# A change to a kernel

A Trainium2 kernel in raw Bass. Each change is traced through the code before it is run; then its result is given, and at the end why.

## The inputs

From the reference program:

~~~python
D_MODEL = 1024
BATCH = 1
SEQ = 512
DEPTH = 2
DEC_BATCH = 8
DEC_SEQ = 16
PAST_LEN = 128
CHUNK = 64
N_META = 16
QBLOCK = 128
EPS = 1e-6
H_A = 8
HD_A = 64
DA = H_A * 2 * HD_A
H_B = 8
Q_LORA = 768
KV_LORA = 256
NOPE_B = 64
ROPE_B = 32
V_B = 64
ROPE_THETA = 10000.0
NUM_BUCKETS = 32
MAX_DISTANCE = 128
D_FF = 2816
CONV_W = 3
IN_SPLITS = (DA, 2 * DA, 3 * DA, 3 * DA + Q_LORA, 3 * DA + Q_LORA + KV_LORA + ROPE_B,
             3 * DA + Q_LORA + KV_LORA + ROPE_B + D_MODEL)
N_IN = 3 * DA + Q_LORA + KV_LORA + ROPE_B + 2 * D_MODEL
kernel_name = "hybrid_diffattn_mla_convffn_stream_step"
_drawn_inputs = setup_inputs
def setup_inputs(seed: int = 0) -> dict:
    key = jax.random.key(seed)
    ks = jax.random.split(key, 28)
    f32 = jnp.float32
    def nrm(k, shape, scale=1.0):
        return jax.random.normal(k, shape, f32) * scale
    def gain(k, shape):
        return 1.0 + 0.05 * jax.random.normal(k, shape, f32)
    return {
        "x_prompt": nrm(ks[0], (BATCH, SEQ, D_MODEL)),
        "x_sample": nrm(ks[1], (DEC_BATCH, DEC_SEQ, D_MODEL)),
        "cache_a_k": nrm(ks[2], (DEPTH, DEC_BATCH, PAST_LEN, H_A, 2 * HD_A)),
        "cache_a_v": nrm(ks[3], (DEPTH, DEC_BATCH, PAST_LEN, H_A, 2 * HD_A)),
        "cache_b_ckv": nrm(ks[4], (DEPTH, DEC_BATCH, PAST_LEN, KV_LORA)),
        "cache_b_krope": nrm(ks[5], (DEPTH, DEC_BATCH, PAST_LEN, ROPE_B)),
        "state_ffn_conv": nrm(ks[6], (DEPTH, DEC_BATCH, CONV_W - 1, 2 * D_FF)),
        "meta_tokens": nrm(ks[7], (N_META, D_MODEL)),
        "rel_bias_table": nrm(ks[8], (NUM_BUCKETS, H_A), 0.5),
        "norm_mix_g": gain(ks[9], (DEPTH, D_MODEL)),
        "w_in": nrm(ks[10], (DEPTH, D_MODEL, N_IN), D_MODEL ** -0.5),
        "a_lambda": nrm(ks[11], (DEPTH, 4, HD_A), 0.1),
        "a_subln_g": gain(ks[12], (DEPTH, 2 * HD_A)),
        "b_q_norm_g": gain(ks[13], (DEPTH, Q_LORA)),
        "w_b_uq": nrm(ks[14], (DEPTH, Q_LORA, H_B, NOPE_B + ROPE_B), Q_LORA ** -0.5),
        "b_kv_norm_g": gain(ks[15], (DEPTH, KV_LORA)),
        "w_b_ukv": nrm(ks[16], (DEPTH, KV_LORA, H_B, NOPE_B + V_B), KV_LORA ** -0.5),
        "w_a_br": nrm(ks[17], (DEPTH, DA, D_MODEL), DA ** -0.5),
        "w_b_br": nrm(ks[18], (DEPTH, H_B * V_B, D_MODEL), (H_B * V_B) ** -0.5),
        "w_out": nrm(ks[19], (DEPTH, D_MODEL, D_MODEL), D_MODEL ** -0.5),
        "norm_ffn_g": gain(ks[20], (DEPTH, D_MODEL)),
        "w_up": nrm(ks[21], (DEPTH, D_MODEL, 2 * D_FF), D_MODEL ** -0.5),
        "conv_w": nrm(ks[22], (DEPTH, CONV_W, 2 * D_FF), CONV_W ** -0.5),
        "conv_b": nrm(ks[23], (DEPTH, 2 * D_FF), 0.02),
        "w_down": nrm(ks[24], (DEPTH, D_FF, D_MODEL), D_FF ** -0.5),
        "final_norm_g": gain(ks[25], (D_MODEL,)),
    }
def setup_inputs(seed=0):
    import zlib
    import numpy as np
    out = dict(_drawn_inputs(seed))
    spreads = {}
    factors = {'b_q_norm_g': 8.0, 'conv_b': 2.748}
    for name, (base, spread) in spreads.items():
        noise = np.random.default_rng([zlib.crc32(name.encode()), seed]).standard_normal(out[name].shape)
        drawn = base * np.exp(spread * noise) if base else spread * noise
        out[name] = __import__('jax').numpy.asarray(drawn.astype(out[name].dtype))
    for name, factor in factors.items():
        out[name] = (out[name] * factor).astype(out[name].dtype)
    return out
~~~

## The kernel

This version passes the check below. Parts that the changes do not touch are left out, as marked.

~~~python
import math
from contextlib import ExitStack
import numpy as np
import concourse.bass as bass
from concourse import mybir
from concourse.alu_op_type import AluOpType as ALU
F32 = mybir.dt.float32
F32R = mybir.dt.float32r
ACT = mybir.ActivationFunctionType
AX = mybir.AxisListType.X
ds = bass.ds
P = 128
D = 1024
KD = D // P
DEPTH = 2
SEQ, META, STREAMS, DEC, PAST = 512, 16, 8, 16, 128
CHUNK = 64
H, HD = 8, 64
Q_LORA, KV_LORA, NOPE, ROPE, VB = 768, 256, 64, 32, 64
# ... lines 20 to 24 left out
PM = META + SEQ
T = PM + STREAMS * DEC
HALF = T // 2
NEW = PM
QT = SEQ // P
SKEYS = PAST + META + DEC
REL = PM + P - 1
# ... lines 32 to 37 left out
COL_KR = COL_CKV + KV_LORA
COL_GA = COL_KR + ROPE
COL_GB = COL_GA + D
# ... lines 41 to 46 left out
B_V = B_K + KD
B_MIX = B_V + KD
# ... lines 49 to 59 left out
TILES = [(0, META)] + [(META + P * t, P) for t in range(QT)] + [(NEW, P)]
# ... lines 61 to 73 left out
UW = 2 + PM + STREAMS * (2 + DEC)
CW = UW - 2
def build(nc, x_prompt, x_sample, cache_a_k, cache_a_v, cache_b_ckv, cache_b_krope, state_ffn_conv,
# ... lines 77 to 82 left out
    with ctx:
        base = (nc.sbuf_base + 31) // 32 * 32
        room = nc.sbuf_usable_end - base
        at = [0]
# ... lines 87 to 96 left out
        def run(start, *what):
            out = []
            for name, shape, *dt in what:
                out.append(place(name, shape, start, *dt))
                start += (4 * int(np.prod(shape[1:])) + 31) // 32 * 32
            return out
        hT = keep("hT", [P, KD, T])
        hn_hi = keep("hn_hi", [P, KD, T], F32R)
        hn_lo = keep("hn_lo", [P, KD, T], F32R)
# ... lines 106 to 143 left out
        ckv_tok, = run(ZX, ("ckv_tok", [P, len(TILES), KV_LORA + ROPE]))
        mla_eT, = run(names["ukT"][0], ("mla_eT", [P, 2, QT + 1, P]))
        mla_vs, = run(names["mla_eT"][1], ("mla_vs", [P, 2, QT + 1, VB]))
        assert names["mla_vs"][1] <= names["ukT"][1]
        mla_qs, = run(names["uk"][0], ("mla_qs", [P, 2, SEQ]))
        c_past, kr_past, c_mn = run(ZX, ("c_past", [P, 4, KV_LORA]), ("kr_past", [P, 4, ROPE]), ("c_mn", [P, KV_LORA]))
        c_keyT, kr_keyT, qa_s, qpe_s, c_e, c_eT, c_eT2 = run(
            names["kbT"][0], ("c_keyT", [P, KC, SKEYS]), ("kr_keyT", [P, SKEYS]), ("qa_s", [P, KC, P]),
            ("qpe_s", [P, P]), ("c_e", [P, SKEYS]), ("c_eT", [P, P]), ("c_eT2", [P, P]))
        qT, kT = run(R1, ("qT", [P, KD, T]), ("kT", [P, KD, T]))
        oa_hi, oa_lo = run(R1, ("oa_hi", [P, KD, T], F32R), ("oa_lo", [P, KD, T], F32R))
        ob_hi, ob_lo, v_tok, v_meta, oT_new = run(
            Z, ("ob_hi", [P, 4, T], F32R), ("ob_lo", [P, 4, T], F32R), ("v_tok", [P, QT, D]),
# ... lines 157 to 167 stand in the diff
            ZW, ("d_s", [P, 2, 2, PM]), ("d_bias", [P, 2, PM]), ("d_qs", [P, 2, SEQ]),
            ("d_eT", [P, 2, QT + 1, P]), ("d_ks", [P, 2, PM]))
        o_stage, = run(names["d_qs"][0], ("o_stage", [P, 2, SEQ]))
        on_sq, on_rstd, on_t = run(ZW, ("on_sq", [P, H, P + META]), ("on_rstd", [P, H, P + META]),
                                   ("on_t", [P, H, P + META]))
        m_hi, m_lo, gate, mixed = run(
            names["ob_lo"][1], ("m_hi", [P, KD, T], F32R), ("m_lo", [P, KD, T], F32R),
            ("gate", [P, 2, T]), ("mixed", [P, 2, T]))
        s_hi, s_lo = run(R1, ("s_hi", [P, KD, T], F32R), ("s_lo", [P, KD, T], F32R))
        ZF = names["lam_rows"][1]
        up, conv, gsig, prod, act32, st_inT, st_in, st_out, st_rows = run(
# ... lines 179 to 181 left out
        yT, = run(R1, ("yT", [P, KD, T]))
        y_tok, = run(ZF, ("y_tok", [P, len(TILES), D]))
        line_dram = nc.dram_tensor("bias_line_dram", (H, P, REL), F32, kind="Internal").ap()
        toeplitz = bass.AP(line_dram.tensor, P - 1, [[P * REL, H], [REL - 1, P], [1, PM]])
        acc = ctx.enter_context(nc.psum_tensor("acc", [P, 2, 2, 512], F32))
        tp = ctx.enter_context(nc.psum_tensor("tp", [P, 2, 512], F32))
        tq = ctx.enter_context(nc.psum_tensor("tq", [P, 2, 512], F32))
        tpt = [x[:, :, :].rearrange("p a (b n) -> p (a b) n", n=P) for x in (tp, tq)]
        def accs(slot, rows=slice(0, P)):
            return acc[rows, slot, :, 0:HALF]
        def halves(ap):
            return ap.rearrange("p (c n) -> p c n", c=2)
        def one(ap):
            return ap.rearrange("p o n -> p (o n)")
# ... lines 196 to 199 left out
        raw_loaded, hi_done, w_split, block_done, acc_free = (
            sems(n) for n in ("raw_loaded", "hi_done", "w_split", "block_done", "acc_free"))
        past_wait = sem("past_wait")
# ... lines 203 to 222 left out
        cs = {n: sem(f"cs_{n}") for n in ("turned", "keys", "staged", "scores", "max", "exp", "p",
# ... lines 224 to 226 left out
        stage_ready, kv_turned, tok_ready, tok_stored, k_copied, v_copied = (
            sems(n) for n in ("stage_ready", "kv_turned", "tok_ready", "tok_stored", "k_copied", "v_copied"))
        dk_loaded, dv_loaded = sems("dk_loaded"), sems("dv_loaded")
        dn = {n: sem(f"dn_{n}") for n in ("turned", "keys_lo", "keys_hi", "staged", "scores", "max", "exp", "mix",
# ... lines 231 to 236 left out
        gate_ready, gate_used, m_done = sem("gate_ready"), sem("gate_used"), sem("m_done")
# ... lines 238 to 243 left out
        y_ready, y_turned, y_tok_done, y_stored = (
            sem(n) for n in ("y_ready", "y_turned", "y_tok_done", "y_stored"))
# ... lines 246 to 258 left out
        def _(e):
# ... lines 260 to 265 left out
            w_in_v = w_in.rearrange("l (k p) n -> l p k n", p=P)
# ... lines 267 to 269 left out
            a_br_v = w_a_br.rearrange("l (k p) n -> l p k n", p=P)
            b_br_v = w_b_br.rearrange("l (k p) n -> l p k n", p=P)
# ... lines 272 to 278 left out
            def load(l, b, i, nk, src):
                slot = free(l, b, i)
                e.dma_start(w_raw[:, slot, 0:nk, :], src).then_inc(raw_loaded[slot], 48)
            ak = cache_a_k.rearrange("l s t h e -> l s t (h e)")
            av = cache_a_v.rearrange("l s t h e -> l s t (h e)")
            avp = a_v_prompt.rearrange("l b t h e -> l (b t) (h e)")
            avs = a_v_sample.rearrange("l s q h e -> l s q (h e)")
            with e.Fori(0, DEPTH) as l:
# ... lines 287 to 289 left out
                for dst, src in (
# ... lines 291 to 300 left out
                    e.dma_start(dst, src).then_inc(par_loaded, 16)
                def columns(b0, pairs, src, first=0):
                    with e.Fori(first, pairs) as i:
                        for j in range(2):
                            nk, ap = src(i * 2 + j, j)
# ... lines 306 to 310 left out
                e.dma_start(w_raw[:, slot, :, 0:96], w_in_v[l][:, :, COL_KR - 64:COL_KR + ROPE]).then_inc(raw_loaded[slot], 16)
                e.dma_start(w_raw[:, slot, :, 96:112], w_in_v[l][:, :, COL_KR + 16:COL_KR + 32]).then_inc(raw_loaded[slot], 16)
                e.dma_start(w_raw[:, slot, :, 112:128], w_in_v[l][:, :, COL_KR:COL_KR + 16]).then_inc(raw_loaded[slot], 16)
# ... lines 314 to 336 left out
                        e.dma_start(kr_past[:, two, :], cache_b_krope[l][ds(i * 4 + 2 * half, 2)].rearrange("s t r -> t s r")).then_inc(cs_loaded[half], 16)
                        for k in (2 * half, 2 * half + 1):
                            e.dma_start(c_mn[32 * k + META:32 * k + 2 * META, :], b_ckv_sample[l][ds(i * 4 + k, 1)].rearrange("o t r -> (o t) r")).then_inc(cs_loaded[half], 16)
                load(l, B_Q + 1, 0, KD, qkv(1))
# ... lines 341 to 348 stand in the diff
                    for k in range(4):
                        n = i * 4 + k
                        x = k % 2
                        if k < 2:
# ... lines 353 to 355 left out
                        e.sem_inc(past_wait, 1)
                        e.dma_start(k_past[:, x, :], ak[l][ds(n, 1)].rearrange("o t n -> (o t) n")).then_inc(dk_loaded[x], 16)
                        if k < 2:
                            e.wait_ge(dn["out"], l * STREAMS + i * (3 + k))
# ... lines 360 to 372 stand in the diff
                    mix_block(0, *divmod(jn, 4))
                with e.Fori(1, KD // 2) as i:
                    for jn in range(8):
                        mix_block(i, *divmod(jn, 4))
                columns(B_OUT, KD // 2, lambda t, j: (KD, out_v[l][:, :, ds(t * P, P)]))
                for g, (f0, n) in enumerate(GROUPS):
                    with e.Fori(0, n) as i:
# ... lines 380 to 389 stand in the diff
            def block_ready(l, b, i):
                slot = b % 2
                n = b // 2 + i
                e.wait_ge(w_split[slot], uses(l, slot, n + 1))
                e.wait_ge(acc_free[slot], uses(l, slot, n))
                e.sem_inc(past_wait, 1)
                return slot
            def product(slot, k, nk, x_hi, x_lo):
# ... lines 398 to 401 left out
                for c in range(2):
                    cols = slice(c * HALF, (c + 1) * HALF)
                    last = mm(acc[:, slot, c, 0:HALF], w_lo[:, slot, k, :], x_hi[:, k, cols], start=False, stop=(k == nk - 1))
# ... lines 405 to 428 left out
            def prompt_attention(kind, l, keys, qs, maps, sc, eT):
                a = att[kind]
                def scores(i2, u, first=False):
# ... lines 432 to 436 left out
                    e.wait_ge(a["max"], l * H * QT if first else step - 1 if maps == 1 or i in (1, 2) else step)
# ... lines 438 to 445 left out
                    last.then_inc(a["scores"], 1)
# ... lines 447 to 505 left out
            with e.Fori(0, DEPTH) as l:
# ... lines 507 to 526 left out
                for t, (c0, n) in enumerate(TILES):
                    dst = (tp, tq)[t % 2]
# ... lines 529 to 605 left out
                def latent_values(step, k, past):
# ... lines 607 to 610 left out
                    for c in range(KC):
                        dst = tq[:, 0, c * P:(c + 1) * P]
# ... lines 613 to 649 left out
                def tile_turned(i, j):
# ... lines 651 to 655 left out
                    last.then_inc(kv_turned[j], 1)
# ... lines 657 to 666 left out
                for s in range(2):
                    e.wait_ge(acc_free[s], uses(l, s, (B_MIX - s + 1) // 2))
# ... lines 669 to 678 left out
                def new_scores(step, k0, k1):
                    e.wait_ge(dn["staged"], step + 1)
# ... lines 681 to 684 left out
                    last.then_inc(dn["scores"], 1)
# ... lines 686 to 695 left out
                def past_values(step, i, k):
                    e.wait_ge(dv_loaded[k % 2], l * (48 * STREAMS // 2) + i * 96 + (48 * (k // 2) + 48))
# ... lines 698 to 743 left out
                def outputs_turned(i, j, first=False):
                    n = l * H + i * 2 + j
                    e.wait_ge(os_ready, n + 1)
                    e.wait_ge(oa_done, n if first and j == 0 else n - 1)
# ... lines 748 to 751 left out
                for j in range(2):
                    outputs_turned(0, j, first=True)
                with e.Fori(1, H // 2) as i:
                    for j in range(2):
                        outputs_turned(i, j)
# ... lines 757 to 764 stand in the diff
                for j in range(2):
                    mix_tile(0, j, first=(j == 0))
                with e.Fori(1, KD // 2) as i:
                    for j in range(2):
                        mix_tile(i, j)
                e.wait_ge(m_done, l * KD + KD)
                e.sem_inc(past_wait, 1)
                job(l, B_OUT, KD // 2, KD, m_hi, m_lo)
# ... lines 773 to 810 left out
            for t, (c0, n) in enumerate(TILES):
                if t == 0:
                    continue
                if t >= 3:
                    e.wait_ge(y_tok_done, t - 2)
# ... lines 816 to 819 left out
        def _(e):
            act = e.activation
            def split(l, b, i=0):
                slot, n = b % 2, b // 2 + i
                e.wait_ge(raw_loaded[slot], 48 * uses(l, slot, n + 1))
                e.wait_ge(block_done[slot], uses(l, slot, n))
                e.sem_inc(past_wait, 1)
                act(w_hi[:, slot], w_raw[:, slot], ACT.Copy).then_inc(hi_done[slot], 1)
            def arrived(l, b, i=0):
                slot = b % 2
                e.wait_ge(block_done[slot], uses(l, slot, b // 2 + i + 1))
                e.sem_inc(past_wait, 1)
                return slot
# ... lines 833 to 838 left out
            def root(index, slot, width):
# ... lines 840 to 842 left out
                act(halves(rstd[:, slot]), tq[:, :, 0:HALF], ACT.Sqrt, scale=1.0 / width, bias=eps[:, 0:1]).then_inc(rms_ready, 1)
# ... lines 844 to 897 left out
            with e.Fori(0, DEPTH) as l:
# ... lines 899 to 942 left out
                for pr in range(H // 2):
                    e.wait_ge(kb_mm, l * (H // 2) + pr + 1)
                    e.sem_inc(past_wait, 1)
                    act(halves(kbT[0:NOPE, 2 * pr, :]), acc[0:NOPE, pr % 2, :, 0:PM // 2], ACT.Copy).then_inc(kb_even, 1)
                for t in range(QT + 1):
                    e.wait_ge(vb_mm, l * (QT + 1) + t + 1)
                    e.sem_inc(past_wait, 1)
                    dst = vb_meta[:] if t == 0 else vb_tok[:, t - 1, :]
                    act(dst, acc[0:TILES[t][1], t % 2, 0, :], ACT.Copy).then_inc(vb_done, 1)
# ... lines 952 to 966 left out
                with e.Fori(0, STREAMS // 4) as i:
                    for k in range(5):
                        n = l * STREAMS + i * 4 + k
                        step = l * (STREAMS + 1) + i * 4 + k
                        if k < 4:
                            e.wait_ge(cs["turned"], n + 1)
                            e.wait_ge(cs["scores"], step)
                            e.sem_inc(past_wait, 1)
                            act(c_keyT[:, :, 0:PAST], tp[:, 0, 0:2 * P].rearrange("p (k n) -> p k n", k=KC), ACT.Copy)
                            act(kr_keyT[64:96, 0:PAST], tp[0:ROPE, 0, 2 * P:3 * P], ACT.Copy).then_inc(cs["keys"], 1)
# ... lines 977 to 985 left out
                act(ob_hi[:, :, META:NEW], obT[:], ACT.Copy).then_inc(ob_hi_done, 1)
                job(l, B_Q, KD // 2, lambda t, s: act(halves(one(qT[:, ds(t, 1), :])), accs(s), ACT.Copy).then_inc(acc_free[s], 1))
                def staged(what, i, j):
# ... lines 989 to 991 left out
                    e.wait_ge(kv_turned[j], n)
                    e.wait_ge(k_copied[j], l * (KD // 2) + (KD // 2 if what else i))
                    e.sem_inc(past_wait, 1)
                    act(halves(stage[:, j]), accs(s), ACT.Copy).then_inc(acc_free[s], 1)
                    e.drain().then_inc(stage_ready[j], 1)
                def stored(what, i, j):
# ... lines 998 to 1002 left out
                    e.wait_ge(kv_turned[j], n + 1)
                    e.wait_ge(tok_stored[j], n * 48)
# ... lines 1005 to 1007 left out
                    act(tok_out[:, j, 1:, :], tpt[j][:, 1:len(TILES), :], ACT.Copy).then_inc(tok_ready[j], 1)
                    e.wait_ge(tok_ready[j], n + 1)
                    e.sem_inc(past_wait, 1)
                    e.dma_start(outp_v[l][0:META, ds(h, 1), :].rearrange("p o e -> p (o e)"), tok_out[0:META, j, 0, :]).then_inc(tok_stored[j], 16)
                    e.dma_start(outp_v[l][META:, ds(h, 1), :].rearrange("(t p) o e -> p t (o e)", p=P), tok_out[:, j, 1:1 + QT, :]).then_inc(tok_stored[j], 16)
                    e.dma_start(outs_v[l][:, ds(h, 1), :].rearrange("p o e -> p (o e)"), tok_out[:, j, 1 + QT, :]).then_inc(tok_stored[j], 16)
# ... lines 1014 to 1031 left out
                def new_turned(step, n, k, past):
# ... lines 1033 to 1036 left out
                    if past:
                        act(pdT[:].rearrange("p g n -> p (g n)"), tq[:, 0, 0:P], ACT.Copy)
                    act(pdT2[32 * k:32 * k + rows, k % 2].rearrange("p g n -> p (g n)"), tq[0:rows, 0, P:2 * P], ACT.Copy).then_inc(dn["pT"], 1)
                with e.Fori(0, STREAMS // 4) as i:
                    for k in range(5):
                        step = l * (STREAMS + 1) + i * 4 + k
                        if k < 4:
                            e.wait_ge(dn["turned"], l * STREAMS + i * 4 + k + 1)
                            e.wait_ge(dn["scores"], step)
                            e.sem_inc(past_wait, 1)
                            act(keyT[:, 0:4, 0:PAST], tpt[0][:, 0:4, :], ACT.Copy).then_inc(dn["keys_lo"], 1)
                        if k:
                            new_turned(step - 1, i * 4 + k - 1, k - 1, True)
                        if k < 4:
                            new_exp(step, SKEYS)
# ... lines 1052 to 1057 stand in the diff
                act(on_sq[:], oT_new[:], ACT.Square).then_inc(on_squared, 1)
                e.wait_ge(on_summed, l + 1)
                e.sem_inc(past_wait, 1)
                rv = on_rstd[:].rearrange("p h n -> p (h n)")
                for c in range(3):
                    last = act(rv[:, c * 384:(c + 1) * 384], acc[:, c // 2, c % 2, 0:384], ACT.Sqrt, scale=1.0 / P, bias=eps[:, 0:1])
                last.then_inc(on_rms, 1)
                with e.Fori(0, H // 2) as i:
                    for j in range(2):
                        n = l * H + i * 2 + j
# ... lines 1068 to 1089 stand in the diff
                e.wait_ge(st_turned, l + 1)
                e.sem_inc(past_wait, 1)
                act(st_inT[:], tp[:].rearrange("p a n -> p (a n)")[:, 0:STREAMS * 2 * 2 * FT], ACT.Copy).then_inc(st_ready, 1)
                def up_rows(x, ag, b, i):
                    sl = arrived(l, b, i)
                    act(up[:, x, ag, 2:2 + HALF], acc[:, sl, 0, 0:HALF], ACT.Copy)
                    act(up[:, x, ag, 2 + HALF:2 + PM], acc[:, sl, 1, 0:PM - HALF], ACT.Copy)
                    act(up[:, x, ag, 2 + PM:].rearrange("p (s w) -> p s w", w=18)[:, :, 2:], acc[:, sl, 1, PM - HALF:HALF].rearrange("p (s w) -> p s w", w=DEC), ACT.Copy).then_inc(acc_free[sl], 1)
                def gate_side(g, f0, t, x):
# ... lines 1099 to 1102 left out
                    act(gsig[:, 0:CW], conv[:, 1, 0:CW], ACT.Sigmoid).then_inc(gsig_done, 1)
# ... lines 1104 to 1141 left out
            for t in range(1, len(TILES)):
                e.wait_ge(y_turned, t)
                act(y_tok[:, t, :].rearrange("p (k n) -> p k n", k=KD), tpt[t % 2][:, :, :], ACT.Copy).then_inc(y_tok_done, 1)
            e.wait_ge(so_stored, DEPTH * 64)
            e.wait_ge(ckv_stored, DEPTH * 96)
            for j in range(2):
                e.wait_ge(tok_stored[j], DEPTH * KD * 48)
        @block.vector
        def _(e):
            stt, tt, ts, copy = e.scalar_tensor_tensor, e.tensor_tensor, e.tensor_scalar, e.tensor_copy
            def split(l, b, i=0):
                slot, n = b % 2, b // 2 + i
                e.wait_ge(hi_done[slot], uses(l, slot, n + 1))
                e.sem_inc(past_wait, 1)
                tt(w_lo[:, slot], w_raw[:, slot], w_hi[:, slot].bitcast(F32), ALU.subtract).then_inc(w_split[slot], 1)
            def arrived(l, b, i=0):
                slot = b % 2
                e.wait_ge(block_done[slot], uses(l, slot, b // 2 + i + 1))
                e.sem_inc(past_wait, 1)
                return slot
# ... lines 1162 to 1172 left out
            def normalize(index, slot, count, src, nk, gain, lo, hi):
                inverse_rms(index, slot)
                for k in range(nk + 1):
                    if k < nk:
                        e.drain()
                        stt(normed[:, k % 2], src[:, k], par[:, gain + k:gain + k + 1], rstd[:, slot], ALU.mult, ALU.mult).then_inc(normed_ready, 1)
                    if k:
                        e.wait_ge(normed_hi, count + k)
                        e.sem_inc(past_wait, 1)
                        tt(lo[:, k - 1], normed[:, (k - 1) % 2], hi[:, k - 1].bitcast(F32), ALU.subtract).then_inc(normed_lo, 1)
# ... lines 1183 to 1188 left out
            def turned_by(dst, slot):
                tt(halves(ropes[64:96, 0]), accs(slot, slice(64, 96)), halves(turn[64:96]), ALU.mult)
                tt(halves(ropes[64:96, 1]), accs(slot, slice(96, 128)), halves(turn[96:128]), ALU.mult).then_inc(acc_free[slot], 1)
                e.drain()
                return tt(dst, ropes[64:96, 0], ropes[64:96, 1], ALU.add)
            def prompt_attention(kind, l, maps, sc):
                a = att[kind]
                def maxima(i2, u, first=False):
# ... lines 1197 to 1207 left out
                    for m in range(maps):
                        c = 2 * (u % 2) + m
                        half, bank = score_bank(maps, u, m)
                        src = acc[:, half].rearrange("p c n -> p (c n)")[:, bank * 512:bank * 512 + n]
# ... lines 1212 to 1276 left out
            with e.Fori(0, DEPTH) as l:
# ... lines 1278 to 1320 left out
                def query_head(i, j):
# ... lines 1322 to 1325 left out
                    turned_by(one(qbT[64:96, ds(h, 1), :]), s).then_inc(qb_done, 1)
# ... lines 1327 to 1338 left out
                for pr in range(H // 2):
# ... lines 1340 to 1342 left out
                    copy(halves(kbT[0:NOPE, 2 * pr + 1, :]), acc[64:128, pr % 2, :, 0:PM // 2]).then_inc(kb_odd, 1)
                for h in range(H):
                    e.wait_ge(qa_mm, l * H + h + 1)
                    e.sem_inc(past_wait, 1)
                    copy(q_abs[:, :, h, :], tq[:, h % 2, 0:288].rearrange("p (k n) -> p k n", k=KC)).then_inc(qa_done, 1)
                prompt_attention("mla", l, 1, lambda u, m: ms[:, u % 2])
                e.wait_ge(sbias_loaded, 16 * 6 * H)
                def latent_scores(step, nk):
                    e.wait_ge(cs["scores"], step + 1)
# ... lines 1352 to 1354 left out
                    ts(negmax[:, 0:1], maxes[:, 0:1], -MLA_SCALE, None, ALU.mult).then_inc(cs["max"], 1)
# ... lines 1356 to 1359 left out
                    ts(c_e[:, 0:nk], c_e[:, 0:nk], recips[:, 0:1], None, ALU.mult).then_inc(cs["p"], 1)
                def latent_output(step, cols):
                    e.wait_ge(cs["out"], step + 1)
                    e.sem_inc(past_wait, 1)
                    copy(o_lat[:, :, :, cols], tq[:, 0, 0:KC * P].rearrange("p (k h q) -> p k h q", k=KC, h=H)).then_inc(cs["out_done"], 1)
# ... lines 1365 to 1386 left out
                tt(ob_lo[:, :, META:NEW], obT[:], ob_hi[:, :, META:NEW].bitcast(F32), ALU.subtract).then_inc(ob_done, 1)
                job(l, B_Q, KD // 2, None)
                with e.Fori(0, KD // 2) as i:
                    for j in range(2):
# ... lines 1391 to 1393 left out
                        copy(one(kT[:, ds(i * 2 + j, 1), :]), stage[:, j]).then_inc(k_copied[j], 1)
                job(l, B_V, KD // 2, None)
                def new_scores(step, nk, bias0):
                    e.wait_ge(dn["scores"], step + 1)
# ... lines 1398 to 1401 left out
                    ts(negmax[:, 0:2], maxes[:, 0:2], -1.0, None, ALU.mult).then_inc(dn["max"], 1)
# ... lines 1403 to 1409 left out
                def new_output(n, cols, src):
                    e.wait_ge(dn["summed"], l * OUTPUTS + n + 1)
                    e.sem_inc(past_wait, 1)
                    copy(oT_new[:, :, cols], src).then_inc(dn["out_done"], 1)
                with e.Fori(0, STREAMS // 4) as i:
                    for k in range(5):
                        step = l * (STREAMS + 1) + i * 4 + k
                        if k < 4:
                            e.wait_ge(dn["turned"], l * STREAMS + i * 4 + k + 1)
                            e.wait_ge(dn["scores"], step)
                            e.sem_inc(past_wait, 1)
                            copy(keyT[:, 4:8, 0:PAST], tpt[0][:, 4:8, :]).then_inc(dn["keys_hi"], 1)
                            new_scores(step, SKEYS, 0)
                        if k in (2, 4):
                            pr = k // 2 - 1
                            new_output(i * 2 + pr, ds((i * 2 + pr) * 2 * DEC, 2 * DEC), tq[:, 1, :].rearrange("p (h n) -> p h n", h=H)[:, :, pr * 2 * DEC:(pr + 1) * 2 * DEC])
# ... lines 1426 to 1431 stand in the diff
                e.reciprocal(diff_rstd, diff_rstd)
                e.drain()
                def scaled(i, j, first=False):
                    h = i * 2 + j
                    e.wait_ge(os_turned, l * H + h - (0 if first else 1))
                    e.sem_inc(past_wait, 1)
                    for t in range(QT):
                        last = ts(o_stage[:, j, t * P:(t + 1) * P], one(qT[:, ds(h, 1), t * P:(t + 1) * P]), diff_rstd[:, ds(h * QT + t, 1)], None, ALU.mult)
                    last.then_inc(os_ready, 1)
                def low_part(i, j):
# ... lines 1442 to 1444 left out
                    stt(one(oa_lo[:, ds(h, 1), META:NEW]), (tp, tq)[j][:, 0, :], sub_gain, one(oa_hi[:, ds(h, 1), META:NEW]).bitcast(F32), ALU.mult, ALU.subtract).then_inc(oa_done, 1)
                scaled(0, 0, first=True)
# ... lines 1447 to 1453 left out
                low_part(H // 2 - 1, 1)
                e.wait_ge(on_rms, l + 1)
                e.sem_inc(past_wait, 1)
# ... lines 1457 to 1482 stand in the diff
                    e.drain().then_inc(h_updates, 1)
                def residual_squared(slot):
                    def update(t, s):
                        residual(t, s)
                        add_squares(slot, one(hT[:, ds(t, 1), :]))
# ... lines 1488 to 1494 left out
                normalize(l * NORMS + 3, SS_SLOT[3], l * SPLIT_TILES + KD + KQ, hT, KD, C_FFN, hn_lo, hn_hi)
                e.drain().then_inc(layer_start, 1)
                def convolve(f0, t, x):
# ... lines 1498 to 1501 left out
                    for ag in (1, 0):
# ... lines 1503 to 1508 left out
                        stt(c, up[:, x, ag, 2:2 + CW], par[:, ds(f + 4 * FT, 1)], c, ALU.mult, ALU.add).then_inc(up_used[x] if ag == 0 else gconv_done, 1)
                def gated(f0, t):
# ... lines 1511 to 1516 left out
                    new = [y[:, 2 + PM:UW].rearrange("p (s w) -> p s w", w=18)[:, :, 0:DEC] for y in (prod, gsig)]
# ... lines 1518 to 1521 left out
                    tt(one(s_lo[:, ds(t, 1), :]), act32[:], one(s_hi[:, ds(t, 1), :]).bitcast(F32), ALU.subtract).then_inc(s_done, 1)
# ... lines 1523 to 1552 left out
        def _(e):
            copy = e.tensor_copy
            def stage_heads(kind, l, rows, src, dst, biased):
                a = att[kind]
                def stage_pair(i2, first):
                    for hh in range(2):
                        done = l * (H * QT) + i2 * 2 * QT - (0 if first else (1 - hh) * QT)
                        e.wait_ge(a["scores"], done)
# ... lines 1561 to 1563 left out
                        copy(dst[rows, hh], one(src[rows, ds(i2 * 2 + hh, 1), META:NEW])).then_inc(a["qs"], 1)
# ... lines 1565 to 1586 left out
            for h in range(H):
                for m in range(2):
                    row = 32 * (h % 4) + 16 * m
                    for col, n, rel in ((0, PAST, -PAST), (PAST, META, -PAST - META), (PAST + META, DEC, 0)):
                        src = bass.AP(line_dram.tensor, h * P * REL + rel - REL0, [[REL - 1, DEC], [1, n]])
                        e.dma_start(sbias[row:row + DEC, h // 4, col:col + n], src).then_inc(sbias_loaded, 16)
            with e.Fori(0, DEPTH) as l:
# ... lines 1594 to 1607 left out
                def staged(step, q0, a0, new):
                    e.drain()
                    e.wait_ge(cs["scores"], step)
                    e.sem_inc(past_wait, 1)
                    for k in range(KC):
                        copy(qa_s[:, k, :].rearrange("p (h q) -> p h q", h=H), q_abs[:, k, :, a0])
                        if new:
                            copy(c_keyT[:, k, PAST:PAST + META], ckvT[:, k, 0:META])
                            copy(c_keyT[:, k, PAST + META:], ckvT[:, k, q0])
                    e.drain()
                    if new:
                        copy(kr_keyT[64:96, PAST:PAST + META], krT[64:96, 0:META])
                        copy(kr_keyT[64:96, PAST + META:], krT[64:96, q0])
                    copy(qpe_s[64:96, :].rearrange("p (h q) -> p h q", h=H), qbT[64:96, :, q0]).then_inc(cs["staged"], 1)
# ... lines 1622 to 1652 stand in the diff
                e.sem_inc(past_wait, 1)
                e.drain()
                stage_heads("diff", l, slice(0, P), qT, d_qs, True)
                e.wait_ge(h_updates, l * H_LAYER + H_SETUP + KD)
# ... lines 1657 to 1664 left out
                with e.Fori(0, FT // 2) as i:
                    for x in range(2):
# ... lines 1667 to 1670 left out
                        for ag in range(2):
                            copy(streams[ag][:, :, 0:2], sin[:, :, :, ds(t + ag * FT, 1)].rearrange("p s j o -> p s (j o)")).then_inc(up_filled, 1)
                        e.wait_ge(up_ready, l * FT + t + 1)
                        e.sem_inc(past_wait, 1)
                        for ag in range(2):
                            copy(sout[:, 0:2, ds(t + ag * FT, 1)].rearrange("p r o -> p (r o)"), up[:, x, ag, PM:PM + 2]).then_inc(st_saved[x], 1)
                            copy(sout[:, 2:, ds(t + ag * FT, 1)].rearrange("p (s j) o -> p s (j o)", j=2), streams[ag][:, :, DEC:]).then_inc(st_saved[x], 1)
# ... lines 1678 to 1717 left out
    data = {n: _np.ascontiguousarray(inputs[n]) for n in _INS}
# ... lines 1719 to 1727 left out
~~~

## The check

Each version is built for the chip and then run in the instruction-level simulator with its race detector on. The run must end, and the outputs must be finite and agree with the reference within bounds. A version can fail by a data race, a semaphore race, a deadlock, NaN or inf, wrong values, a read of memory that it has not written, or a refusal by the build. The simulator fills memory that was never written with NaN and refuses most reads of bytes that still belong to an earlier tile.

## Change 1, to the kernel above

~~~diff
--- before.py
+++ after.py
@@ -157,11 +157,11 @@
             ("v_meta", [META, D]), ("oT_new", [P, H, P + META]))
         ZW = names["oT_new"][1]
         stage, tok_out = run(ZW, ("stage", [P, 2, T]), ("tok_out", [P, 2, len(TILES), P]))
-        keyT, d_e, q_bd, v_mn, k_past, v_past = run(
-            ZW, ("keyT", [P, H, SKEYS]), ("d_e", [P, 2, SKEYS]), ("q_bd", [P, H, 2 * DEC]), ("v_mn", [P, D]),
-            ("k_past", [P, 2, D]), ("v_past", [P, 2, D]))
-        pdT, = run(names["v_past"][1], ("pdT", [P, 2, 64]))
-        assert names["k_past"][0] >= names["tok_out"][1]
+        v_past, v_mn, keyT, d_e, q_bd, k_past = run(
+            ZW, ("v_past", [P, 2, D]), ("v_mn", [P, D]), ("keyT", [P, H, SKEYS]), ("d_e", [P, 2, SKEYS]),
+            ("q_bd", [P, H, 2 * DEC]), ("k_past", [P, 2, D]))
+        pdT, = run(names["k_past"][1], ("pdT", [P, 2, 64]))
+        assert names["keyT"][0] >= names["tok_out"][1]
         pdT2, = run(names["par_rows"][0], ("pdT2", [P, 2, 2, 64]))
         o_sq, = run(names["par_rows"][0], ("o_sq", [P, 2, P]))
         ds_, d_bias, d_qs, d_eT, d_ks = run(
@@ -341,8 +341,8 @@
                 columns(B_Q, 3 * KD // 2, lambda t, j: (KD, qkv(t)), first=1)
                 def mix_block(i, j, n):
                     t = i * 2 + j
-                    nk, src = ((KD, w_in_v[l][:, :, ds(t * P + COL_GA, P)]), (KD, a_br_v[l][:, :, ds(t * P, P)]),
-                               (KD, w_in_v[l][:, :, ds(t * P + COL_GB, P)]), (4, b_br_v[l][:, :, ds(t * P, P)]))[n]
+                    nk, src = ((KD, w_in_v[l][:, :, ds(t * P + COL_GA, P)]), (KD, w_in_v[l][:, :, ds(t * P + COL_GB, P)]),
+                               (KD, a_br_v[l][:, :, ds(t * P, P)]), (4, b_br_v[l][:, :, ds(t * P, P)]))[n]
                     load(l, B_MIX + 4 * j + n, i * 4, nk, src)
                 mix_block(0, 0, 0)
                 with e.Fori(0, STREAMS // 4) as i:
@@ -360,13 +360,13 @@
                         else:
                             e.wait_ge(dn["out"], l * STREAMS + n - 1)
                         e.sem_inc(past_wait, 1)
-                        e.dma_start(v_past[:, x, :], av[l][ds(n, 1)].rearrange("o t n -> (o t) n")).then_inc(dv_loaded[x], 16)
                         if k == 0:
                             for j in range(2):
                                 e.wait_ge(tok_stored[j], l * (48 * KD) + 48 * KD)
                                 e.sem_inc(past_wait, 1)
                                 e.wait_ge(v_copied[j], l * (KD // 2) + KD // 2)
                                 e.sem_inc(past_wait, 1)
+                        e.dma_start(v_past[:, x, :], av[l][ds(n, 1)].rearrange("o t n -> (o t) n")).then_inc(dv_loaded[x], 16)
                         e.dma_start(v_mn[32 * k:32 * k + META, :], avp[l, 0:META, :]).then_inc(dv_loaded[x], 16)
                         e.dma_start(v_mn[32 * k + META:32 * k + 2 * META, :], avs[l][ds(n, 1)].rearrange("o t n -> (o t) n")).then_inc(dv_loaded[x], 16)
                 for jn in range(1, 8):
@@ -380,10 +380,11 @@
                         for j in range(2):
                             load(l, B_UP[g] + j, i, KD, up_v[l][:, :, ds(i * P + (f0 * P + j * D_FF), P)])
                     columns(B_DOWN[g], KD // 2, lambda t, j: (n, down_v[l][:, f0:f0 + n, ds(t * P, P)]))
-            e.wait_ge(y_tok_done, len(TILES) - 1)
-            e.dma_start(y_prompt.rearrange("b (t p) d -> p (b t) d", p=P), y_tok[:, 1:1 + QT, :]).then_inc(y_stored, 16)
-            e.dma_start(y_sample.rearrange("s q d -> (s q) d"), y_tok[:, 1 + QT, :]).then_inc(y_stored, 16)
-            e.wait_ge(y_stored, 32)
+            for t in range(1, len(TILES)):
+                e.wait_ge(y_tok_done, t)
+                dst = y_prompt[0, P * (t - 1):P * t, :] if t <= QT else y_sample.rearrange("s q d -> (s q) d")
+                e.dma_start(dst, y_tok[:, t, :]).then_inc(y_stored, 16)
+            e.wait_ge(y_stored, 16 * (len(TILES) - 1))
         @block.tensor
         def _(e):
             mm = e.matmul
@@ -757,8 +758,8 @@
                 e.wait_ge(on_rms, l + 1)
                 e.sem_inc(past_wait, 1)
                 def mix_tile(i, j, first=False):
-                    for n, (nk, xh, xl) in enumerate(((KD, hn_hi, hn_lo), (KD, oa_hi, oa_lo), (KD, hn_hi, hn_lo), (4, ob_hi, ob_lo))):
-                        if first and n == 1:
+                    for n, (nk, xh, xl) in enumerate(((KD, hn_hi, hn_lo), (KD, hn_hi, hn_lo), (KD, oa_hi, oa_lo), (4, ob_hi, ob_lo))):
+                        if first and n == 2:
                             e.wait_ge(on_done, l + 1)
                             e.sem_inc(past_wait, 1)
                         project(l, B_MIX + 4 * j + n, i * 4, nk, xh, xl)
@@ -1052,6 +1053,7 @@
                 step = l * (STREAMS + 1) + STREAMS
                 new_exp(step, META)
                 new_turned(step, STREAMS, 3, False)
+                split(l, B_MIX + 1)
                 prompt_attention("diff", l, 2, lambda u, m: ds_[:, u % 2, m], d_eT)
                 e.drain()
                 act(diff_rstd, diff_ss, ACT.Sqrt, scale=1.0 / P, bias=eps[:, 0:1]).then_inc(dss_rms, 1)
@@ -1068,22 +1070,31 @@
                         e.wait_ge(os_turned, n + 1)
                         e.sem_inc(past_wait, 1)
                         act(one(oa_hi[:, ds(i * 2 + j, 1), META:NEW]), (tp, tq)[j][:, 0, :], ACT.Copy, scale=sub_gain).then_inc(oa_hi_done, 1)
+                def gate_tile(i, j, n):
+                    s = arrived(l, B_MIX + 4 * j + n, i * 4)
+                    if n == 0:
+                        e.wait_ge(gate_used, l * KD + i * 2 + j)
+                        e.sem_inc(past_wait, 1)
+                    act(halves(gate[:, n]), accs(s), ACT.Sigmoid).then_inc(acc_free[s], 1)
+                    e.drain().then_inc(gate_ready, 1)
+                def mix_tile(i, j):
+                    for n in range(4):
+                        split(l, B_MIX + 4 * j + n + 1, i * 4)
+                        if n < 2:
+                            gate_tile(i, j, n)
+                split(l, B_MIX + 2)
+                gate_tile(0, 0, 0)
                 e.wait_ge(on_scaled, l + 1)
                 e.sem_inc(past_wait, 1)
                 act(oa_hi[:, :, NEW:T], on_t[:, :, 0:P], ACT.Copy, scale=sub_gain)
                 act(oa_hi[:, :, 0:META], on_t[:, :, P:], ACT.Copy, scale=sub_gain).then_inc(on_hi_done, 1)
-                with e.Fori(0, KD // 2) as i:
+                split(l, B_MIX + 3)
+                gate_tile(0, 0, 1)
+                split(l, B_MIX + 4)
+                mix_tile(0, 1)
+                with e.Fori(1, KD // 2) as i:
                     for j in range(2):
-                        for n in range(4):
-                            b = B_MIX + 4 * j + n
-                            split(l, b + 1, i * 4)
-                            if n % 2 == 0:
-                                s = arrived(l, b, i * 4)
-                                if n == 0:
-                                    e.wait_ge(gate_used, l * KD + i * 2 + j)
-                                    e.sem_inc(past_wait, 1)
-                                act(halves(gate[:, n // 2]), accs(s), ACT.Sigmoid).then_inc(acc_free[s], 1)
-                                e.drain().then_inc(gate_ready, 1)
+                        mix_tile(i, j)
                 job(l, B_OUT, KD // 2, None)
                 root(l * NORMS + 3, SS_SLOT[3], D)
                 high_parts(l * SPLIT_TILES + KD + KQ, KD, hn_hi)
@@ -1426,6 +1437,7 @@
                 step = l * (STREAMS + 1) + STREAMS
                 new_scores(step, META, PAST + META)
                 new_output(OUTPUTS - 1, slice(P, P + META), tq[:, 1, 0:P].rearrange("p (h q) -> p h q", h=H))
+                split(l, B_MIX + 1)
                 prompt_attention("diff", l, 2, lambda u, m: ds_[:, u % 2, m])
                 e.wait_ge(dss_rms, l + 1)
                 e.sem_inc(past_wait, 1)
@@ -1457,26 +1469,32 @@
                 e.reciprocal(on_rstd[:], on_rstd[:])
                 e.drain()
                 tt(on_t[:], oT_new[:], on_rstd[:], ALU.mult).then_inc(on_scaled, 1)
+                split(l, B_MIX + 2)
                 e.wait_ge(on_hi_done, l + 1)
                 e.sem_inc(past_wait, 1)
                 stt(oa_lo[:, :, NEW:T], on_t[:, :, 0:P], sub_gain, oa_hi[:, :, NEW:T].bitcast(F32), ALU.mult, ALU.subtract)
                 stt(oa_lo[:, :, 0:META], on_t[:, :, P:], sub_gain, oa_hi[:, :, 0:META].bitcast(F32), ALU.mult, ALU.subtract).then_inc(on_done, 1)
-                with e.Fori(0, KD // 2) as i:
+                def mix_tile(i, j, first=False):
+                    t = i * 2 + j
+                    for n in range(4):
+                        b = B_MIX + 4 * j + n
+                        if not first or n >= 2:
+                            split(l, b + 1, i * 4)
+                        if n >= 2:
+                            e.wait_ge(gate_ready, l * (2 * KD) + t * 2 + n - 1)
+                            s = arrived(l, b, i * 4)
+                            tt(halves(mixed[:, n - 2]), accs(s), halves(gate[:, n - 2]), ALU.mult).then_inc(acc_free[s], 1)
+                    e.drain().then_inc(gate_used, 1)
+                    tt(mixed[:, 0], mixed[:, 0], mixed[:, 1], ALU.add)
+                    e.drain()
+                    copy(one(m_hi[:, ds(t, 1), :]), mixed[:, 0])
+                    e.drain()
+                    tt(one(m_lo[:, ds(t, 1), :]), mixed[:, 0], one(m_hi[:, ds(t, 1), :]).bitcast(F32), ALU.subtract).then_inc(m_done, 1)
+                mix_tile(0, 0, first=True)
+                mix_tile(0, 1)
+                with e.Fori(1, KD // 2) as i:
                     for j in range(2):
-                        t = i * 2 + j
-                        for n in range(4):
-                            b = B_MIX + 4 * j + n
-                            split(l, b + 1, i * 4)
-                            if n % 2:
-                                e.wait_ge(gate_ready, l * (2 * KD) + t * 2 + (n + 1) // 2)
-                                s = arrived(l, b, i * 4)
-                                tt(halves(mixed[:, n // 2]), accs(s), halves(gate[:, n // 2]), ALU.mult).then_inc(acc_free[s], 1)
-                        e.drain().then_inc(gate_used, 1)
-                        tt(mixed[:, 0], mixed[:, 0], mixed[:, 1], ALU.add)
-                        e.drain()
-                        copy(one(m_hi[:, ds(t, 1), :]), mixed[:, 0])
-                        e.drain()
-                        tt(one(m_lo[:, ds(t, 1), :]), mixed[:, 0], one(m_hi[:, ds(t, 1), :]).bitcast(F32), ALU.subtract).then_inc(m_done, 1)
+                        mix_tile(i, j)
                 def residual(t, s):
                     h = halves(one(hT[:, ds(t, 1), :]))
                     tt(h, accs(s), h, ALU.add).then_inc(acc_free[s], 1)
@@ -1622,31 +1640,30 @@
                 with e.Fori(0, STREAMS) as s:
                     staged(l * (STREAMS + 1) + s, ds(s * DEC + NEW, DEC), ds(s * DEC, DEC), True)
                 staged(l * (STREAMS + 1) + STREAMS, slice(0, META), slice(P, P + META), False)
+                for j in range(2):
+                    e.wait_ge(k_copied[j], l * (KD // 2) + KD // 2)
+                e.sem_inc(past_wait, 1)
+                e.memset(q_bd[:], 0.0)
+                e.memset(pdT2[:], 0.0)
+                def staged_new(step, q0, new):
+                    e.drain()
+                    e.wait_ge(dn["scores"], step)
+                    e.sem_inc(past_wait, 1)
+                    if new:
+                        copy(keyT[:, :, PAST:PAST + META], kT[:, :, 0:META])
+                        copy(keyT[:, :, PAST + META:], kT[:, :, q0])
+                    e.drain()
+                    copy(q_bd[0:HD, :, 0:DEC], qT[0:HD, :, q0])
+                    copy(q_bd[HD:, :, DEC:], qT[HD:, :, q0]).then_inc(dn["staged"], 1)
+                staged_new(l * (STREAMS + 1), ds(NEW, DEC), True)
+                e.drain()
                 with e.Fori(0, KD // 2) as i:
                     for j in range(2):
                         e.wait_ge(tok_ready[j], l * KD + KD // 2 + i + 1)
                         e.sem_inc(past_wait, 1)
                         copy(v_tok[:, :, ds((i * 2 + j) * P, P)], tok_out[:, j, 1:1 + QT, :])
                         copy(v_meta[:, ds((i * 2 + j) * P, P)], tok_out[0:META, j, 0, :]).then_inc(v_copied[j], 1)
-                for j in range(2):
-                    e.wait_ge(tok_stored[j], l * (48 * KD) + 48 * KD)
-                    e.wait_ge(kv_turned[j], l * KD + KD)
-                    e.wait_ge(k_copied[j], l * (KD // 2) + KD // 2)
-                e.sem_inc(past_wait, 1)
-                e.drain()
-                e.memset(q_bd[:], 0.0)
-                e.memset(pdT2[:], 0.0)
-                def staged_new(step, q0, new):
-                    e.drain()
-                    e.wait_ge(dn["scores"], step)
-                    e.sem_inc(past_wait, 1)
-                    if new:
-                        copy(keyT[:, :, PAST:PAST + META], kT[:, :, 0:META])
-                        copy(keyT[:, :, PAST + META:], kT[:, :, q0])
-                    e.drain()
-                    copy(q_bd[0:HD, :, 0:DEC], qT[0:HD, :, q0])
-                    copy(q_bd[HD:, :, DEC:], qT[HD:, :, q0]).then_inc(dn["staged"], 1)
-                with e.Fori(0, STREAMS) as s:
+                with e.Fori(1, STREAMS) as s:
                     staged_new(l * (STREAMS + 1) + s, ds(s * DEC + NEW, DEC), True)
                 staged_new(l * (STREAMS + 1) + STREAMS, slice(0, META), False)
                 e.wait_ge(dn["out_done"], (l + 1) * OUTPUTS)
~~~

### Trace

1. Hunks in order.
 - Layout at ZW: reorders `v_past, v_mn, keyT, d_e, q_bd, k_past`, then `pdT`, with a new assert.
 - Sync `mix_block`: swaps sources n=1 and n=2.
 - Sync stream loop: the `v_past` load moves below the `tok_stored`/`v_copied` waits.
 - Sync tail: five y stores, each after its own `y_tok_done`; final wait 16*5.
 - PE `mix_tile`: swaps operands n=1/n=2; the `on_done` wait moves to n=2.
 - ACT: `split(B_MIX+1)` before the diff attention; gates now n=0,1; tile 0 peeled.
 - Vector: early splits of B_MIX+1 and +2; products at n=2,3.
 - GpSimd: memsets and stream 0's `staged_new` go ahead of the `v_tok` copies; `tok_stored` and `kv_turned` waits and one drain go.

2. Space, in bytes per partition from ZW. T=656, so `stage` is 0–5248 and `tok_out` (2*6*128*4) is 5248–11392. New: `v_past` 0–8192, `v_mn` 8192–12288, `keyT` (8*160*4) 12288–17408, `d_e` –18688, `q_bd` –19712, `k_past` –27904, `pdT` –28416. The old sum also ended at 27904 before `pdT`, so the total does not grow. The assert compares 12288 with 11392 and holds.

3. Does `v_past`, now over `stage` and `tok_out`, land while they are in use? The load follows `e.wait_ge(tok_stored[j], l * (48 * KD) + 48 * KD)` and the `v_copied` wait for both j. At l=0 that is 384, or 8 stores groups per j: four K and four V. Each group's stores follow `tok_ready`, which follows the PE's `kv_turned`, so PE reads of `stage` are over. Vector's reads of `stage` are over because V staging waits `k_copied[j]` at KD//2. GpSimd's reads of `tok_out` end with `v_copied`. At k=1 the load is later on the same waiting issuer. At i=1 slot 0 waits `dn["out"]` at 3 (n=2 done) and slot 1 at 4.

4. `k_past` now has the bytes old `v_past` had, and is issued just before the old load. The guard in lines 353-355 is left out. The old load's additional wait at i=0, k<2 was `dn["out"] >= l * STREAMS`, which belongs to the previous layer; the B_Q through B_V loads ahead of it on the queue already need this layer's earlier blocks consumed. Nothing of the current stream phase other than `k_past` sits at 19712–27904.

5. GpSimd's removed waits. `kv_turned` and `tok_stored` guarded `keyT`, `d_e` and `q_bd` against `stage`/`tok_out`; these now begin at 12288, past 11392. What remains to be needed is qT and kT. kT is complete when both `k_copied` reach l*4+4. qT is written by ACT before K staging, and `e.drain().then_inc(stage_ready[j], 1)` comes after it, then Vector's copy raises `k_copied`. Both are ordered.
 The memsets of `q_bd` and `pdT2` are followed by the drain at the head of `staged_new` and another before the `q_bd` copies, so the zeros cannot overtake. `pdT2`'s old reader is the previous layer's PE work; `par_rows` was consumed at this layer's start. `dn["scores"] >= l*9` is already met for step 0.
 Could stream 0's staging block the V copies for ever? It needs only K copies, and no K step needs this layer's `v_copied`: K precedes V on ACT, PE and Vector. Streams 1 to 7 use `Fori(1, STREAMS)` with steps l*9+s, so nine `dn["staged"]` increments per layer remain.

6. Does `v_mn` read stale bytes it did not read before? If the value product spans rows not yet loaded (lines 698 on are left out), the old location also held unwritten areas: old `v_mn` 7424–11520 covered `tok_out`'s meta tile for j=1, whose rows above 15 `tok_out` never writes, and 128 bytes past its end. The new one has 896 bytes past it. The waits `dv_loaded` for each row group are unchanged, with three 16-increments per stream.

7. Later aliasing. `d_s` 0–8448 now covers `v_past`; Vector writes it after `new_output(OUTPUTS - 1, ...)` waited on `dn["summed"]`, by which time PE has read every value. `d_bias` and `d_qs` are staged after GpSimd's `dn["out_done"]` wait. `d_eT` 16768–21888 covers `d_e`, `q_bd`, `k_past`, all consumed by then.

8. Early split of B_MIX+1. Sync loads it after the stream loop, whose last wait is `dn["out"] >= l*8+6`. ACT and Vector reach the split after the META step, so PE can satisfy that. ACT waits `block_done` for the slot's previous B_V block, which PE has finished. No cycle here.

9. Tile 0 by hand, blocks B..B+3, slots 0,1,0,1 (B_MIX's parity only renames them).
 PE runs B after `on_rms`; its weights were split at the end of B_V. ACT `split(B+2)` waits block B, then gate 0 waits B, frees slot 0, and `gate_ready`=1. PE runs B+1 with early-split weights. ACT waits `on_scaled`, writes the new columns of `oa_hi`, and raises `on_hi_done`. Vector raised `on_scaled` before its `split(B+2)`, whose `hi_done` ACT issued before waiting on `on_scaled`; no circle. Vector raises `on_done`; PE runs B+2. ACT `split(B+3)` waits B+1, gate 1 frees slot 1, `gate_ready`=2; `split(B+4)` waits B+2.
 Vector at n=2 splits B+3, waits `gate_ready` l*16+1, multiplies, frees slot 0; at n=3 splits B+4, waits l*16+2, frees slot 1. Every block is split once: ACT B+1..B+4, Vector likewise, since `first` skips n=0 and n=1.

10. Tile 1: ACT's gate 0 waits `gate_used` l*8+1, raised after both tile-0 products, so one wait protects both gate halves. Splits run B+5..B+8 and need B+3..B+6 done; B+6 needs Vector's split at n=1, which precedes its products. Last trip i=3, j=1, n=3: index B_MIX+8 with i*4=12 is B_OUT, as `job` expects.

11. Is `acc_free[slot]`, now raised by both ACT and Vector, a race? Per slot ACT's release must be seen by PE before the next block, and Vector's release follows that block's `block_done`, so increments alternate in a fixed order. The banks of the two slots differ.

12. Early gate bytes. `m_hi` starts at `v_tok`; `v_tok`+`v_meta`+`oT_new` is 16384+4096+4608=25088, and `gate` starts 41984 in, so ZW+16896–22144. `on_t` ends at 13824 and `o_stage` at 16768. Of the diff attention's buffers `gate` meets only `d_eT`/`d_ks`, read by PE before block B. `mixed` at 22144 is similarly clear.

13. Values: n=1 is COL_GB with `hn`, n=2 `w_a_br` with `oa`, n=3 `w_b_br` with nk=4. Products pair gate 0 with a, gate 1 with b. PE's `on_done` at n=2 precedes the first read of `oa`.

14. Stores: t=1..4 write rows 128(t-1) onward, t=5 the 128 sample rows. The total of 80 is awaited; the Trainium skill's DMA page says only the full count shows landing, and only the full sum is used.

15. No fault found. The riskiest access is the `v_past` load over `stage`/`tok_out`, closed by the `tok_stored` and `v_copied` waits now above it. Unseen `free` and lines 353-355 leave modest doubt. The forecast is a pass.

Verdict before the run: it passes the check (chance of passing: 85 in 100).

### Result

The version passed the check.

## Why change 1 passed

A near version failed with a data race:

~~~text
RaceCondition: Serialization hazard (Pool instruction with Q7 core 0 reading SBUF partitions 64-79 then Pool instruction with Q7 core 4 reading SBUF partitions 64-79): the earlier instruction is Pool instruction #173 and engine Pool is only synchronized with Pool instructions through #171 when the current instruction issues; two Q7 cores both reading, or both writing, the same 16 SBUF partitions at the same time can corrupt data and hang the Pool engine (seen on trn2 hardware). Make the Pool engine wait for the earlier instruction's completion before it issues the current one.
Earlier instruction:
[cut]
~~~

From that version to this one:

~~~diff
--- before.py
+++ after.py
@@ -1657,4 +1657,5 @@
                     copy(q_bd[HD:, :, DEC:], qT[HD:, :, q0]).then_inc(dn["staged"], 1)
                 staged_new(l * (STREAMS + 1), ds(NEW, DEC), True)
+                e.drain()
                 with e.Fori(0, KD // 2) as i:
                     for j in range(2):
~~~

The weak place is GpSimd's new order. Stream 0's staging now comes directly before the V copies. It ends with `copy(q_bd[HD:, :, DEC:], qT[HD:, :, q0])`, whose operands start at partition 64, so Q7 core 0 reads 64-79. Next, `copy(v_tok[:, :, ...], tok_out[:, j, 1:1 + QT, :])` starts at partition 0, so core 4 reads 64-79.

The only wait between them, on `tok_ready[j]`, concerns ACT's V tiles and not Pool's own completion. The added `e.drain()` after `staged_new(l * (STREAMS + 1), ds(NEW, DEC), True)` orders the two.

The near version differs by that line alone, and its message names exactly cores 0 and 4 on 64-79, with Pool synchronized only through #171. Instruction #173 is likely the upper `q_bd` copy and the later one the first `v_tok` copy; the listing is cut.

The Trainium skill's GPSIMD page adds that consecutive Pool instructions are no barrier. The later streams are covered by the drain opening each `staged_new`. In the kernel before the change, the V copies came first and a drain followed them before the memsets.

On a chip. No chip run of this version is shown, and a pass in the simulator leaves that open.

The trace in hindsight. The forecast was right, but the trace never reached the riskiest place. Step 1 says "one drain go"; in fact the drain before the memsets goes and another is added after stream 0's staging, so the count is unchanged. Step 5 says "What remains to be needed is qT and kT"; ordering between Pool's own cores was needed too, and the added drain supplies it. Step 15 names the `v_past` load as "The riskiest access"; the near run shows it was the unmentioned handover from the upper `q_bd` copy to `v_tok`. Recounted, the byte sums of steps 2, 6, 7 and 12 and the semaphore values of steps 3, 8, 9 and 10 hold. Steps 4 and 6 leaned on left-out lines; the simulator pass settles those doubts for the simulator only.

To carry over. When Pool work is reordered, list the start partition of each neighbouring operand and count the cores from it.
